# A change to a kernel

A Trainium2 kernel in Tile for eight cores. Each change is traced through the code before it is run; then its result is given, and at the end why.

## The inputs

From the reference program:

~~~python
D_MODEL = 1024
BATCH = 1
SEQ = 1024
DEPTH = 1
N_META = 16
D_MIX = D_MODEL
EPS = 1e-6
DIFF_HEADS = 4
DIFF_QK_DIM = 64
DIFF_V_DIM = 2 * DIFF_QK_DIM
DIFF_WIDTH = DIFF_HEADS * DIFF_V_DIM
ATTN_BLOCK = 128
REL_BUCKETS = 32
REL_MAX_DIST = 128
HGRN_HEADS = 4
HGRN_EXPAND = 128
HGRN_WIDTH = D_MIX - DIFF_WIDTH
HGRN_HEAD_V = HGRN_WIDTH // HGRN_HEADS
HGRN_KDIM = HGRN_HEADS * HGRN_EXPAND
HGRN_CHUNK = 16
COL_SIZES = [DIFF_HEADS * 2 * DIFF_QK_DIM,
             DIFF_HEADS * 2 * DIFF_QK_DIM,
             DIFF_WIDTH,
             HGRN_KDIM,
             HGRN_KDIM,
             HGRN_WIDTH,
             HGRN_WIDTH]
IN_COLS = sum(COL_SIZES)
SPLITS = [int(s) for s in np.cumsum(COL_SIZES)[:-1]]
D_FF = 2816
CONV_WIDTH = 3
kernel_name = "hymba_diffattn_hgrn2_convffn_layer"
_drawn_inputs = setup_float32
def setup_float32(seed: int = 0) -> dict:
    key = jax.random.key(0)
    ks = jax.random.split(key, 17)
    f32 = jnp.float32
    def nrm(k, shape, s):
        return jax.random.normal(k, shape, f32) * s
    def gain(k, shape):
        return 1.0 + 0.02 * jax.random.normal(k, shape, f32)
    return {
        "x": nrm(ks[0], (BATCH, SEQ, D_MODEL), 1.0),
        "meta_tokens": nrm(ks[1], (N_META, D_MODEL), 1.0),
        "rel_bias_table": nrm(ks[2], (REL_BUCKETS, DIFF_HEADS), 0.5),
        "hgrn_lb_logits": nrm(ks[3], (DEPTH + 1, HGRN_KDIM), 0.1),
        "ln_mix_pre": gain(ks[4], (DEPTH, D_MODEL)),
        "ln_mix_post": gain(ks[5], (DEPTH, D_MODEL)),
        "w_in": nrm(ks[6], (DEPTH, D_MODEL, IN_COLS), D_MODEL ** -0.5),
        "diff_lambda": nrm(ks[7], (DEPTH, 4, DIFF_QK_DIM), 0.1),
        "diff_subln": gain(ks[8], (DEPTH, DIFF_V_DIM)),
        "hgrn_gnorm": gain(ks[9], (DEPTH, HGRN_HEAD_V)),
        "w_out": nrm(ks[10], (DEPTH, D_MIX, D_MODEL), D_MIX ** -0.5),
        "ln_ffn_pre": gain(ks[11], (DEPTH, D_MODEL)),
        "ln_ffn_post": gain(ks[12], (DEPTH, D_MODEL)),
        "w_ffn_up": nrm(ks[13], (DEPTH, D_MODEL, 2 * D_FF), D_MODEL ** -0.5),
        "ffn_conv_w": nrm(ks[14], (DEPTH, CONV_WIDTH, 2 * D_FF), CONV_WIDTH ** -0.5),
        "ffn_conv_b": nrm(ks[15], (DEPTH, 2 * D_FF), 0.01),
        "w_ffn_down": nrm(ks[16], (DEPTH, D_FF, D_MODEL), D_FF ** -0.5),
    }
def setup_float32(seed=0):
    import zlib
    import numpy as np
    out = dict(_drawn_inputs(seed))
    spreads = {}
    factors = {'ln_mix_post': 3.299,
     'diff_subln': 4.154,
     'hgrn_gnorm': 5.17,
     'ln_ffn_pre': 3.39,
     'ln_ffn_post': 4.999,
     'ffn_conv_b': 6.939}
    for name, (base, spread) in spreads.items():
        noise = np.random.default_rng([zlib.crc32(name.encode()), seed]).standard_normal(out[name].shape)
        drawn = base * np.exp(spread * noise) if base else spread * noise
        out[name] = __import__('jax').numpy.asarray(drawn.astype(out[name].dtype))
    for name, factor in factors.items():
        out[name] = (out[name] * factor).astype(out[name].dtype)
    return out
def setup_inputs():
    return {k: jnp.asarray(v).astype(jnp.bfloat16) for k, v in setup_float32(0).items()}
~~~

## The kernel

This version passes the check below. Parts that the changes do not touch are left out, as marked.

~~~python
import math
import ml_dtypes
import numpy as np
import concourse.bass as bass
import concourse.tile as tile
from concourse import mybir
from concourse.replica_groups import get_cc_xor_peer_info
BF = mybir.dt.bfloat16
F32 = mybir.dt.float32
I16 = mybir.dt.int16
A = mybir.AluOpType
AF = mybir.ActivationFunctionType
AX = mybir.AxisListType
D = 1024
KT = 8
NM = 16
SEQ = 1024
L = NM + SEQ
FF = 2816
FS = 384
EPS = 1e-6
LAM_INIT = 0.2
CL = 40.0
GROUPS = [list(range(8))]
ORDER = """
hank wl pk:0 pl z1:0 z1:1 lower_bound2 z1a:0 z1a:1 lam2 rbo z2p:0 z2p:1 pq eka:0 z2:0 z3:0 z3a:0 z2:1 z2k:0 zqm z3:1 z3a:1 zq z2k:1 pi mg z4k:0 z4q:0 z3d rc z4k:1 kb:0 kb:1 z4q:1 ei em wl2 ekm pk:1 pg ekb:0 qd k2 k1 ro ekb:1 ekb:1 eka:1 rm:6:1 k3 rm:4:1 eg rm:6:0 z0 xoc k1 rm:6:1 rm:4:1 pv:0 rm:5:1 mm rm:6:0 rm:5:1 mm pt0 rm:5:0 eg sg rm:5:0 rm:4:0 pv:1 rm:7:1 pv:2 sg qb rm:4:0 rm:7:0 mh rm:7:1 mr:1 pv:3 rm:7:0 pt0 rm:2:0 rm:0:0 mr:1 rm:2:0 mh pu z0 ev rm:0:0 sc:0 vtt mq rm:3:0 chain:0 vtt mr:1 mq chain:1 sc:1 sp:1:2 rm:1:0 ms:1 sc:2 sp:1:2 rm:3:0 chain:2 rm:1:0 chain:3 k4 sp:1:1 sp:1:6 se vx sp:1:0 mr:0 ms:1 sg hb sc:3 sp:1:1 sp:1:6 po mr:0 sp:1:0 sp:1:5 mr:0 sp:1:4 sp:1:5 pvs:1 hb ms:0 vx sp:0:0 sp:1:4 sp:0:3 wsc:0 o1 wsc:1 ms:0 sp:0:1 o1 sp:0:0 sp:1:3 sp:0:2 o1 sp:0:3 sp:0:2 sp:0:1 sp:1:3 pvm:1:0 pvs:0 o2v o2 o2 pvm:0:0 pvm:0:1 pvm:0:2 pvm:0:3 sp:1:7 on:0:0 on:0:1 pvm:1:1 pvm:1:2 o3 pvm:1:3 pvm:1:4 sp:1:7 pvm:1:5 pvm:1:6 on:0:0 pvm:1:7 on:1:0 ht on:1:0 on:1:1 ht ot:0:1 ot:0:0 wm:1 ot:1:0 ot:0:0 ot:1:1 ot:0:1 wm:2 wh:0 ot:1:0 ot:1:1 sa wh:1
"""
def input_shard_spec():
    return {}
def _consts():
    ident = np.eye(128, dtype=np.float32).astype(ml_dtypes.bfloat16)
    anti = np.eye(128, dtype=np.float32)[::-1].copy().astype(ml_dtypes.bfloat16)
    d = np.arange(384) - 127
    n = np.maximum(d, 0)
    nf = np.maximum(n, 1).astype(np.float32)
    large = 16 + (np.log(nf / np.float32(16)) / np.float32(math.log(8)) * np.float32(16)).astype(np.int32)
    bucket = np.where(n < 16, n, np.minimum(large, 31))
    oneh = np.zeros((33, 384), np.float32)
    for x in range(384):
        if d[x] < 0:
            oneh[32, x] = -1e30
        else:
            oneh[bucket[x], x] += 1.0
            oneh[31, x] -= 1.0
    oneh = oneh.astype(ml_dtypes.bfloat16)
    leaf = np.triu(np.ones((128, 128), np.int16))
    core = np.zeros((8, 128, 4), np.float32)
    for c in range(8):
        core[c, :, 0] = float(c % 2 == 0)
        core[c, :, 1] = float(c % 2 == 1)
        core[c, :, 2] = float(c < 4)
        core[c, :, 3] = float(c >= 4)
    return ident, anti, oneh, leaf, core
def kernel(tc, ins, outs):
    nc = tc.nc
    V, S, P, T = nc.vector, nc.scalar, nc.gpsimd, nc.tensor
    ident_np, anti_np, oneh_np, leaf_np, core_np = _consts()
    c_ident = nc.inline_tensor(ident_np, name="c_ident")
    c_anti = nc.inline_tensor(anti_np, name="c_anti")
    c_oneh = nc.inline_tensor(oneh_np, name="c_oneh")
    c_leaf = nc.inline_tensor(leaf_np, name="c_leaf")
    c_core = nc.inline_tensor(core_np, name="c_core")
    ET = mybir.EngineType
    pid = nc.partition_id([ET.PE, ET.DVE, ET.Pool])
    head = pid // 2
    par = pid % 2
    fs0 = pid * 256 + pid * 3 // 4 * 128
    fsr = [2 * r + r * 3 // 4 for r in range(8)]
    own = par * 512 + NM
    oth = par * -512 + (NM + 512)
    x2 = ins["x"][0]
    w_in = ins["w_in"][0].rearrange("(k p) c -> p k c", p=128)
    wo_src = ins["w_out"][0].rearrange("(k p) c -> p k c", p=128)
    wu_src = ins["w_ffn_up"][0].rearrange("(k p) c -> p k c", p=128)
    wd_in = ins["w_ffn_down"][0]
    out2 = outs[0][0]
    with (
        tc.sbuf_pool(name="sb", bufs=1) as sb,
        tc.psum_pool(name="psb", bufs=1) as psb,
        tc.tile_pool(name="dr", bufs=1, space=bass.MemoryType.DRAM) as dr,
        tc.manual_schedule(),
    ):
        free = [1]
        def bank_free(*b):
            free[:0] = b
        def bank_take(*b):
            for i in b:
                free.remove(i)
        def bk(i, name):
            return psb.tile([128, 512], F32, name=name, tag=f"b{i}")
        def bkh(i, name):
            return psb.tile([128, 1024], BF, name=name, tag=f"b{i}")
        def nxt():
            b = free.pop(0)
            free.append(b)
            return b
        def ab(name):
            return bk(nxt(), name)
        def abh(name):
            return bkh(nxt(), name)
        def st(shape, dt, name):
            return pool[-1].tile(shape, dt, name=name)
        pool = [sb]
        rS = st([128, 8, 128], BF, "rS")
        rH = st([128, 8, 66], BF, "rH")
        rA = st([128, 8, 130], BF, "rA")
        KP = ((0, 1, 0), (1, 1, 0), (2, 2, 0), (4, 4, 0), (0, 4, 1), (4, 4, 1))
        KX = {(c, k0 + k): (i, k) for i, (k0, n, c) in enumerate(KP) for k in range(n)}
        rX = [st([128, 8, n, 64], BF, f"rX{i}") for i, (_, n, _) in enumerate(KP)]
        rG = [[st([128, 8, 64], BF, f"rG{j}{c}") for c in range(2)] for j in range(3)]
        rO = [st([128, 8, 512], BF, f"rO{j}") for j in range(2)]
        rR = st([128, 8, 128], BF, "rR")
        va_x = st([128, 8, 129], BF, "va_x")
        shared = [va_x[:], rR[:], rS[:], rH[:], rA[:], *[r[:] for r in rX], *[r[:] for q in rG for r in q], *[r[:] for r in rO]]
        ident = st([128, 128], BF, "ident")
        anti = st([128, 128], BF, "anti")
        oneh = st([33, 384], BF, "oneh")
        leaf = st([128, 128], I16, "leaf")
        core = st([128, 4], F32, "core")
        vec1 = st([8, 128], BF, "vec1")
        vec2 = st([4, 128], BF, "vec2")
        vec = st([48, 128], BF, "vec")
        tabx = st([33, 1], BF, "tabx")
        lamv = st([128, 4, 64], BF, "lamv")
        wo = st([128, KT, D], BF, "wo")
        wu = st([128, KT, 2 * FS], BF, "wu")
        xo = st([128, KT, 130], BF, "xo")
        phase_a = tc.sbuf_pool(name="pa", bufs=1)
        pool.append(phase_a.__enter__())
        xT = st([128, KT, L], BF, "xT")
        wf = st([128, KT, 128], BF, "wf")
        wq = st([128, KT, 128], BF, "wq")
        wi = st([128, KT, 128], BF, "wi")
        wg = st([128, KT, 128], BF, "wg")
        wqk = st([128, KT, 128], BF, "wqk")
        wv = st([128, KT, 128], BF, "wv")
        xm = st([16, D], BF, "xm")
        S.dma_start(out=vec1[:], in_=ins["ln_mix_pre"][0].rearrange("(k p) -> k p", p=128))
        S.dma_start(out=ident[:], in_=c_ident[:, :])
        S.dma_start(out=xm[:], in_=ins["meta_tokens"][:, :])
        S.preload_act_table_set("natural_log_exp_and_others")
        SY = nc.sync
        def ldx(k):
            SY.dma_start(out=xT[:, k, NM:L], in_=x2[:, k * 128:(k + 1) * 128], transpose=True)
        for k in range(KT):
            ldx(k)
        spid = SY.partition_id()
        shead = spid // 2
        sfs0 = spid * 256 + spid * 3 // 4 * 128
        SY.dma_start(out=wqk[:, :, 0:64], in_=w_in[:, :, bass.ds(spid * 64, 64)])
        SY.dma_start(out=wqk[:, :, 64:128], in_=w_in[:, :, bass.ds(512 + spid * 64, 64)])
        SY.dma_start(out=wq[:], in_=w_in[:, :, bass.ds(1536 + shead * 128, 128)])
        SY.dma_start(out=wi[:], in_=w_in[:, :, bass.ds(2560 + shead * 128, 128)])
        SY.dma_start(out=wv[:], in_=w_in[:, :, bass.ds(1024 + shead * 128, 128)])
        SY.dma_start(out=wg[:], in_=w_in[:, :, bass.ds(3072 + shead * 128, 128)])
        def ldp(out, src):
            P.dma_start(out=out, in_=src)
        TH = NM + 512
        onesr = st([128, TH], BF, "onesr")
        ones = sb.tile([128, 128], BF, name="ones")
        V.memset(ones[:], 1.0)
        V.memset(onesr[:], 1.0)
        V.memset(tabx[:], 1.0)
        V.memset(vec[:], 0.0)
        ldp(wf[:], w_in[:, :, bass.ds(2048 + head * 128, 128)])
        ldp(oneh[:], c_oneh[:, :])
        ldp(tabx[0:32, :], ins["rel_bias_table"][:, bass.ds(head, 1)])
        ldp(vec2[0:2, :], ins["hgrn_lb_logits"][:, bass.ds(head * 128, 128)])
        ldp(vec2[2:3, :], ins["hgrn_gnorm"][:, :])
        ldp(vec2[3:4, :], ins["diff_subln"][:, :])
        ldp(core[:], c_core[bass.ds(pid, 1), :, :].rearrange("a p c -> (a p) c"))
        ldp(lamv[:].rearrange("p a b -> p (a b)"), ins["diff_lambda"][0].rearrange("a b -> (a b)").partition_broadcast(128))
        onef = st([1, 1], BF, "onef")
        V.memset(onef[:], 1.0)
        epsc = sb.tile([128, 1], F32, name="epsc")
        V.memset(epsc[:], EPS)
        Ab = st([128, 4, 128], BF, "Ab")
        warm = bk(0, "warm")
        for i in range(4):
            T.matmul(warm[:], ones[:], onesr[:, 0:512], start=True, stop=True)
        Am = st([16, 16], BF, "Am")
        stH = st([128, 8, 66], BF, "stH")
        stA = st([128, 8, 130], BF, "stA")
        qT = st([128, L], BF, "qT")
        kT = st([128, L], BF, "kT")
        va_m = st([16, 129], BF, "va_m")
        vown = st([128, 4, 129], BF, "vown")
        rn = st([128, 1], F32, "rn")
        rno = st([128, 4], F32, "rno")
        mxp = st([128, 3, 8], F32, "mxp")
        V.memset(Am[:], 0.0)
        V.memset(va_m[:], 1.0)
        V.memset(mxp[:], -3e38)
        V.memset(rn[:], 0.0)
        P.memset(qT[64:128, :], 0.0)
        P.memset(kT[64:128, :], 0.0)
        P.memset(kT[64:65, :], 1.0)
        V.memset(vown[:, :, 128:129], 1.0)
        with tc.collective(replica_groups=GROUPS, shared_outs=shared, sems=22) as cc:
            sems = list(cc.sems)
            def send_ag(dst, src, pat="R p f -> S p R f"):
                s = sems.pop()
                cc.remote_dma_broadcast_einops(dst, src, remote_sem=s, repeat=pat)
                cc.wait_inc(s, 16, acquire=[dst])
            def send_aa(dst, src):
                s = sems.pop()
                cc.remote_dma_broadcast_einops(dst, src, remote_sem=s, rearrange="R p S f -> S p R f")
                cc.wait_inc(s, 16, acquire=[dst])
            X = {}
            vt1 = sb.tile([128, 8], F32, name="vt1")
            pv = bkh(4, "pv")
            T.transpose(pv[:, 0:8], vec1[:, :], ident[0:8, 0:8])
            V.tensor_copy(vt1[:], pv[:, 0:8])
            for k in range(KT):
                T.transpose(pv[:, 16 + k * 16:16 + (k + 1) * 16], xm[:, k * 128:(k + 1) * 128], ident[0:16, 0:16])
            V.tensor_copy(xT[:, :, 0:NM], pv[:, 16:144].rearrange("p (k t) -> p k t", t=16))
            vt2 = sb.tile([128, 4], F32, name="vt2")
            lbt = st([128, 4], F32, "lbt")
            lb = lbt[:, 2:3]
            def lower_bound():
                pv2 = X["pv2"]
                V.tensor_copy(vt2[:], pv2[:, 0:4])
                V.tensor_tensor(lbt[:, 0:1], vt2[:, 1:2], vt2[:, 0:1], A.subtract)
                V.tensor_scalar(lbt[:, 0:1], lbt[:, 0:1], CL, -CL, A.min, A.max)
            def lower_bound2():
                S.activation(lbt[:, 1:2], lbt[:, 0:1], AF.Exp)
                S.activation(ls[:, 2:4], ls[:, 0:2], AF.Exp)
                V.tensor_scalar(lbt[:, 1:2], lbt[:, 1:2], 1.0, None, A.add)
                V.reciprocal(lbt[:, 2:3], lbt[:, 1:2])
                V.tensor_tensor(lbt[:, 3:4], lbt[:, 2:3], core[:, 0:1], A.mult)
# ... lines 231 to 233 left out
            def lam():
                lv = lamv[:].rearrange("p (a b) c -> p a b c", b=2)
                V.tensor_tensor(lt[:], lv[:, :, 0, :], lv[:, :, 1, :], A.mult)
                V.tensor_reduce(ls[:, 0:2], lt[:], axis=AX.X, op=A.add)
            def lam2():
                V.tensor_tensor(ls[:, 4:5], ls[:, 3:4], ls[:, 2:3], A.subtract)
                V.tensor_scalar(ls[:, 4:5], ls[:, 4:5], -LAM_INIT, None, A.add)
                V.scalar_tensor_tensor(fm[:], ls[:, 4:5], core[:, 1:2], core[:, 0:1], A.mult, A.add)
# ... lines 242 to 247 left out
            for k in range(KT):
                sq = pool[-1].tile([128, L], BF, name="sq", tag="sq", bufs=3)
# ... lines 250 to 303 left out
            G = st([128, TH], F32, "G")
# ... lines 305 to 307 left out
            EQ = st([128, TH], BF, "EQ")
            EK = st([128, TH], BF, "EK")
# ... lines 310 to 313 left out
            QX = st([128, 16, 4, 32], BF, "QX")
# ... lines 315 to 341 left out
            vt = sb.tile([128, 48], F32, name="vt")
            sub8 = sb.tile([128, 1], F32, name="sub8")
            pt = {}
            def tp():
                return pool[-1].tile([128, 128], F32, name="Tp", tag="Tp", bufs=5)
            def proj_own(dst, w):
                for k in range(KT):
                    T.matmul(dst[:], w[:, k, :], xg[:, k, bass.ds(own, 512)], start=k == 0, stop=k == KT - 1)
            def meta(w, m0):
                for k in range(KT):
                    T.matmul(mb[:, m0:m0 + 16], w[:, k, :], xg[:, k, 0:NM], start=k == 0, stop=k == KT - 1,
                             skip_group_check=True)
            def pl():
                T.matmul(psq[1][:], ones[:], sq7[:, 0:512], start=False, stop=True)
            def mg():
                meta(wqk, 64)
                meta(wg, 48)
                for w, c0 in ((wi, 96), (wv, 224)):
                    for k in range(KT):
                        T.matmul(mb[0:16, c0:c0 + 128], xg[:, k, 0:NM], w[:, k, :], start=k == 0, stop=k == KT - 1,
                                 skip_group_check=True)
                T.matmul(mb[0:16, 80:81], rb[:, 0:16], onef[:], start=True, stop=True, skip_group_check=True)
                for b in range(4):
                    T.matmul(mb[:, 81 + b:82 + b], rb[:, NM + b * 128:NM + (b + 1) * 128], onef[:], start=True, stop=True,
                             skip_group_check=True)
            HS = (slice(0, NM + 256), slice(NM + 256, TH))
            HX = (slice(NM, NM + 256), slice(NM + 256, TH))
            def z1(h):
                a, x = HS[h], HX[h]
                V.tensor_tensor(zf[:, x], pf[:, h * 256:h * 256 + 256], rown[:, x], A.mult)
                if h == 0:
                    V.tensor_tensor(zf[:, 0:NM], mb[:, 16:32], rown[:, 0:NM], A.mult)
                V.tensor_scalar(zf[:, a], zf[:, a], -CL, None, A.max)
            def z1a(h):
                a, x = HS[h], HX[h]
                S.activation(ef[:, a], zf[:, a], AF.Exp, scale=-1.0)
                S.activation(l1[:, x], ef[:, x], AF.Ln, bias=1.0)
                S.activation(lf[:, x], ef[:, x], AF.Ln, bias=1.0, scale=lb)
                if h == 0:
                    S.activation(l1[:, 0:NM], ef[:, 0:NM], AF.Ln, bias=1.0, scale=core[:, 0:1])
                    S.activation(lf[:, 0:NM], ef[:, 0:NM], AF.Ln, bias=1.0, scale=lbt[:, 3:4])
            def z2(h):
                a = HS[h]
                V.tensor_tensor_scan(G[:, a], lf[:, a], l1[:, a], 0.0 if h == 0 else G[:, NM + 255:NM + 256], A.add, A.subtract)
            def z2p(h):
                a = HS[h]
                P.tensor_tensor(kk[:, a], lf[:, a], l1[:, a], A.subtract)
            def z2k(h):
                a = HS[h]
                S.activation(kk[:, a], kk[:, a], AF.Exp)
                S.activation(kk[:, a], kk[:, a], AF.Identity, bias=-1.0)
            def z3(h):
                a, x = HS[h], HX[h]
                V.tensor_tensor(Dl[:, x].rearrange("p (c t) -> p c t", t=32), Gc[:, 8 * h:8 * h + 8, :],
                                Gc[:, 8 * h:8 * h + 8, 15:16].to_broadcast([128, 8, 32]), A.subtract)
                if h == 0:
                    V.tensor_scalar(Dl[:, 0:NM], G[:, 0:NM], G[:, 7:8], None, A.subtract)
            def z3a(h):
                a = HS[h]
                S.activation(EK[:, a], Dl[:, a], AF.Exp, scale=-1.0)
                S.activation(EQ[:, a], Dl[:, a], AF.Exp)
            def hank():
                pbk = X["pbk"]
                vrow = st([1, 384], BF, "vrow")
                V.tensor_copy(vrow[:], pbk[0:1, 0:384])
                vdr = dr.tile([1, 384], BF, name="vdr")
                P.dma_start(out=vdr[:], in_=vrow[:])
                va_ = vdr[:]
                SY.dma_start(out=hk[:], in_=bass.AP(tensor=va_.tensor, offset=va_.offset, ap=[[1, 128], [1, 256]]))
            def wl():
                for k in range(0, KT, 2):
                    k_ = (k + 4) % 8
# ... lines 414 to 423 left out
            Gm = Gc[:, :, 15]
            def z3d():
                Gb = Gc[:, :, 15].rearrange("p (b j) -> p b j", j=4)
                V.tensor_tensor(P5[:, 0, :].rearrange("p (b j) -> p b j", j=4), Gb[:, :, 3:4].to_broadcast([128, 4, 4]), Gb, A.subtract)
                V.tensor_scalar(P5[:, 1, 0:4], Gm[:, 0:4], G[:, 7:8], None, A.subtract)
                V.tensor_tensor(P5[:, 1, 4:16].rearrange("p (b j) -> p b j", j=4), Gb[:, 1:4, :],
                                Gb[:, 0:3, 3:4].to_broadcast([128, 3, 4]), A.subtract)
                V.tensor_tensor(dend[:], G[:, TH - 1:TH], Gm[:, 15:16], A.subtract)
                for d in range(1, 4):
                    P.tensor_tensor(P5[:, 1 + d, d:16], Gm[:, d:16], Gm[:, 0:16 - d], A.subtract)
                S.activation(P5[:, 0:2, :], P5[:, 0:2, :], AF.Exp)
                S.activation(dend[:], dend[:], AF.Exp)
                S.activation(P5[:, 2:5, :], P5[:, 2:5, :], AF.Exp)
            def kb(h):
                cs = slice(8 * h, 8 * h + 8)
                V.tensor_tensor(klB[:, h * 256:h * 256 + 256].rearrange("p (c t) -> p c t", t=32),
                                kl[:, NM + h * 256:NM + h * 256 + 256].rearrange("p (c t) -> p c t", t=32),
                                P5[:, 0, cs].unsqueeze(2).to_broadcast([128, 8, 32]), A.mult)
            def qd():
                for d in range(1, 4):
                    f = P5[:, 1 + d, :].rearrange("p (b j) -> p b j", j=4)[:, :, d:4].unsqueeze(3).to_broadcast([128, 4, 4 - d, 32])
                    P.tensor_tensor(QXb[:, :, 0:4 - d, d, :], QXb[:, :, d:4, 0, :], f, A.mult)
            def qb():
                P.tensor_tensor(qB[:].rearrange("p (c t) -> p c t", t=32), QX[:, :, 0, :],
                                P5[:, 1, :].unsqueeze(2).to_broadcast([128, 16, 32]), A.mult)
            def ro():
                S.activation(roth[:], psq[1][:], AF.Ln, bias=epsc[:], scale=1.0 / D)
                S.activation(roth[:], roth[:], AF.Exp, scale=-0.5)
            def rbo():
                P.tensor_copy(rb[:, 0:TH], rown[0:1, :])
            def pq():
                X["pq"] = bk(4, "pq")
                proj_own(X["pq"], wq)
                meta(wq, 32)
            def zq():
                sc = -(128.0 ** -0.5)
                V.scalar_tensor_tensor(qh[:, NM:TH], X["pq"][:], sc, rown[:, NM:TH], A.mult, A.mult)
            def zqm():
                V.scalar_tensor_tensor(qh[:, 0:NM], mb[:, 32:48], -(128.0 ** -0.5), rown[:, 0:NM], A.mult, A.mult)
            def z4k(h):
                a = HS[h]
                V.scalar_tensor_tensor(kl[:, a], EK[:, a], 1e30, kk[:, a], A.min, A.mult)
            def z4q(h):
                x = HX[h]
                V.scalar_tensor_tensor(QX[:, 8 * h:8 * h + 8, 0, :], EQ[:, x].rearrange("p (c t) -> p c t", t=32), 1e30,
                                       qh[:, x].rearrange("p (c t) -> p c t", t=32), A.min, A.mult)
                if h == 0:
                    V.scalar_tensor_tensor(qlm[:], EQ[:, 0:NM], 1e30, qh[:, 0:NM], A.min, A.mult)
            def z0():
                S.activation(E0[:], G[:, NM:TH], AF.Exp)
                yield
                P.tensor_tensor(q0[:], qh[:, NM:TH], E0[:], A.mult)
            def pi():
                X["pi"] = bk(6, "pi")
                for b in range(4):
                    for k in range(KT):
                        T.matmul(X["pi"][:, b * 128:(b + 1) * 128], xg[:, k, bass.ds(par * 512 + (NM + b * 128), 128)],
                                 wi[:, k, :], start=k == 0, stop=k == KT - 1)
            def em():
                S.activation(va_m[:, 0:128], mb[0:16, 224:352], AF.Copy, scale=rn[0:16, 0:1])
                S.copy(zg[:, 0:NM], mb[:, 48:64])
            def wl2():
                for h_ in range(2):
                    SY.dma_start(out=wu[:, :, h_ * FS:(h_ + 1) * FS], in_=wu_src[:, :, bass.ds(sfs0 + h_ * FF, FS)])
            def ei():
                S.activation(vm[:], mb[0:16, 96:224], AF.Copy, scale=rn[0:16, 0:1])
                for b in range(4):
                    S.activation(vh[:, b, :], X["pi"][:, b * 128:(b + 1) * 128], AF.Copy, scale=rno[:, b:b + 1])
            def pg():
                X["pg"] = bk(7, "pg")
                proj_own(X["pg"], wg)
            def eg():
                S.copy(zg[:, NM:TH], X["pg"][:])
                bank_free(7)
                yield
                P.tensor_tensor(zg[:], zg[:], rown[:], A.mult)
            def sg():
                V.tensor_scalar(zc[:], zg[:], -CL, None, A.max)
                yield
                S.activation(zc[:], zc[:], AF.Exp, scale=-1.0)
                S.activation(zc[:], zc[:], AF.Ln, bias=1.0)
                S.activation(zc[:], zc[:], AF.Exp, scale=-1.0)
                yield
                P.tensor_tensor(zg[:], zg[:], zc[:], A.mult)
            def k1():
                pk = bkh(3, "pk")
                for b in range(4):
                    T.transpose(pk[:, b * 128:(b + 1) * 128], klB[:, b * 128:(b + 1) * 128], ident[:])
                T.transpose(pk[0:16, 512:640], kl[:, 0:NM], ident[:])
                yield
                V.tensor_copy(klT[:], pk[:, 0:512].rearrange("p (b c) -> p b c", c=128))
                V.tensor_copy(klm[:], pk[0:16, 512:640])
            def k2():
                pa = X["pa"] = bk(4, "pa")
                T.matmul(pa[:], zer[:], xg[:, 0, 0:512], start=True, stop=False, skip_group_check=True)
                for c in range(16):
                    b, j = c // 4, c % 4
                    T.matmul(pa[j * 32:(j + 1) * 32, c * 32:(b + 1) * 128], kl[:, NM + c * 32:NM + c * 32 + 32],
                             QX[:, c, 0:4 - j, :].rearrange("p d t -> p (d t)"), start=False, stop=c == 15, skip_group_check=True)
            def k3():
                V.copy_predicated(Ab[:], leaf[:].unsqueeze(1).to_broadcast([128, 4, 128]),
                                  X["pa"][:].rearrange("p (b t) -> p b t", t=128))
                bank_free(4)
            def k4():
                V.copy_predicated(Am[:], leaf[0:16, 0:16], X["pam"][0:16, 128:144])
            def pt0():
                X["pam"] = bk(6, "pam")
                T.matmul(X["pam"][0:16, 128:144], kl[:, 0:NM], qlm[:], start=True, stop=True)
                T.matmul(X["pam"][:, 256:384], klm[:], vm[:], start=True, stop=True)
                yield
                X["Tp", 0] = tp()
                V.tensor_copy(X["Tp", 0][:], X["pam"][:, 256:384])
            def pu():
                X["pu"] = bk(5, "pu")
                for b in range(4):
                    T.matmul(X["pu"][:, b * 128:(b + 1) * 128], klT[:, b, :], vh[:, b, :], start=True, stop=True)
            def chain(b):
                Tn = X["Tp", b + 1] = tp()
                V.scalar_tensor_tensor(Tn[:], X["Tp", b][:], P5[:, 1, 4 * b + 3:4 * b + 4], X["pu"][:, b * 128:(b + 1) * 128], A.mult, A.add)
            def sc(b):
                S.copy(Sc[:, b, :], X["Tp", b][:])
            def se():
                V.tensor_scalar(Se[:], X["Tp", 4][:], dend[:], None, A.mult)
                send_ag(rS[:], Se[:])
            def po():
                po, pom = X["po"], X["pom"] = bk(5, "po"), bk(6, "pom")
                T.matmul(pom[:, 0:16], vm[:], Am[:], start=True, stop=True)
                for b in range(4):
                    T.matmul(po[:, b * 128:(b + 1) * 128], vh[:, b, :], Ab[:, b, :], start=b == 0, stop=False, skip_group_check=True)
                    T.matmul(po[:, b * 128:(b + 1) * 128], Sc[:, b, :], qB[:, b * 128:(b + 1) * 128],
                             start=False, stop=False, skip_group_check=True)
            def o1():
                po, pom = X["po"], X["pom"]
                V.tensor_scalar(S0[:], rS[:, bass.ds(head * 2, 1), :].rearrange("p a c -> p (a c)"), core[:, 1:2], None, A.mult)
                yield
                T.matmul(po[:], S0[:], q0[:], start=False, stop=True, skip_group_check=True)
                yield
                S.activation(osq[:, 0:NM], pom[:, 0:NM], AF.Square)
                S.activation(osq[:, NM:TH], po[:], AF.Square)
            def o2():
                pom = X["pom"]
                pn = ab("pn")
                T.matmul(pom[:, 16:32], ones[:], osq[:, 0:NM], start=True, stop=True)
                T.matmul(pn[:], ones[:], osq[:, NM:TH], start=True, stop=True)
                yield
                S.activation(rh[:, 0:NM], pom[:, 16:32], AF.Ln, bias=epsc[:], scale=1.0 / 128)
                S.activation(rh[:, NM:TH], pn[:], AF.Ln, bias=epsc[:], scale=1.0 / 128)
                S.activation(rh[:], rh[:], AF.Exp, scale=-0.5)
            def o2v():
                gn = vt2[:, 2:3]
                V.scalar_tensor_tensor(zg[:, 14:16], X["pom"][:, 14:16], gn, zg[:, 14:16], A.mult, A.mult)
                V.scalar_tensor_tensor(zg[:, NM:TH], X["po"][:], gn, zg[:, NM:TH], A.mult, A.mult)
            def o3():
                V.tensor_tensor(stH[:, :, 0:2], zg[:, 14:16].unsqueeze(1).to_broadcast([128, 8, 2]),
                                rh[:, 14:16].unsqueeze(1).to_broadcast([128, 8, 2]), A.mult)
                V.tensor_tensor(stH[:, :, bass.ds(par * -2 + 2, 64)], zg[:, NM:TH].rearrange("p (b t) -> p b t", t=64),
                                rh[:, NM:TH].rearrange("p (b t) -> p b t", t=64), A.mult)
                send_aa(rH[:], stH[:])
            def xc(b):
                return slice(NM + b * 128, NM + (b + 1) * 128)
            def pk(i):
                X["pqk", i] = bk(i, "pqk")
                for k in range(KT):
                    T.matmul(X["pqk", i][:], wqk[:, k, :], xg[:, k, bass.ds((own, oth)[i], 512)],
                             start=k == 0, stop=k == KT - 1)
            def rc():
                V.tensor_copy(rno[:], mb[:, 81:85])
                V.tensor_copy(rn[0:16, 0:1], mb[0:16, 80:81])
            def eka(i):
                r_ = rown[:, NM:TH] if i == 0 else roth[:]
                V.scalar_tensor_tensor(qT[0:64, bass.ds((own, oth)[i], 512)], X["pqk", i][0:64, :], 0.125, r_[0:64, :], A.mult, A.mult)
            def ekb(i):
                r_ = rown[:, NM:TH] if i == 0 else roth[:]
                if i:
                    S.copy(tk[64:128, 0:512], X["pqk", i][64:128, :])
                    yield
                    P.tensor_tensor(kT[0:64, bass.ds(oth, 512)], tk[64:128, 0:512], r_[64:128, :], A.mult)
                    return
                V.tensor_tensor(kT[0:64, bass.ds((own, oth)[i], 512)], X["pqk", i][64:128, :], r_[64:128, :], A.mult)
            def ekm():
                V.scalar_tensor_tensor(qT[0:64, 0:NM], mb[0:64, 64:80], 0.125, rown[0:64, 0:NM], A.mult, A.mult)
                V.tensor_tensor(kT[0:64, 0:NM], mb[64:128, 64:80], rown[64:128, 0:NM], A.mult)
            def pv(b4):
                if b4 == 0:
                    X["pvx"] = bk(0, "pvx")
                for k in range(KT):
                    T.matmul(X["pvx"][:, b4 * 128:(b4 + 1) * 128], xg[:, k, bass.ds(par * 512 + (NM + b4 * 128), 128)], wv[:, k, :],
                             start=k == 0, stop=k == KT - 1)
            def ev():
                for b in range(4):
                    S.activation(vown[:, b, 0:128], X["pvx"][:, b * 128:(b + 1) * 128], AF.Copy, scale=rno[:, b:b + 1])
                bank_free(0)
            def vx():
                sem = sems.pop()
                V.tensor_copy(va_x[:, bass.ds(par * 4, 4), :], vown[:])
                yield
                for arm in tc.SwitchCoreId([mybir.EngineType.Pool], n=128):
                    c4 = 4 * (arm.logical % 2)
                    peer = get_cc_xor_peer_info(arm.logical, 1, node_id_4=arm.node_id_4)
                    frm = get_cc_xor_peer_info(arm.logical ^ 1, 1, node_id_4=arm.node_id_4)
                    cc.remote_dma(va_x[:, c4:c4 + 4, :], vown[:], remote_sem=sem, pid=peer.peer_pid,
                                  routing_id=peer.peer_routing_id, dma_engine_mask=peer.peer_dma_mask)
                    cc.wait_inc(sem, bin(frm.peer_dma_mask).count("1"), acquire=[va_x[:, 4 - c4:8 - c4, :]])
            def mm():
                psm = ab("psm")
                for j in range(8):
                    T.matmul(psm[:, j * 16:(j + 1) * 16], qT[:, xc(j)], kT[:, 0:NM], start=True, stop=j > 0)
                    if j == 0:
                        T.matmul(psm[:, 0:16], hk[:, 128:256], anti[:, 112:128], start=False, stop=True)
                T.matmul(psm[0:2, 256:272], qT[:, 14:16], kT[:, 0:NM], start=True, stop=False)
                T.matmul(psm[0:2, 256:272], hk[:, 14:16], anti[:, 0:16], start=False, stop=True)
                yield
                V.tensor_reduce(mxp[:, 2, :], psm[:, 0:128].rearrange("p (j t) -> p j t", t=16), axis=AX.X, op=A.max)
                V.tensor_reduce(mxh[:], psm[0:2, 256:272], axis=AX.X, op=A.max)
                V.tensor_scalar(negh[:], mxh[:], -1.0, None, A.mult)
            def rm(j, pc):
                n = min(4, j + 1 - pc * 4) * 128
                sn = ab("sn")
                T.matmul(sn[:, 0:n], qT[:, xc(j)], kT[:, NM + pc * 512:NM + pc * 512 + n], start=True, stop=False, skip_group_check=True)
                if pc == j // 4:
                    o = (j % 4) * 128
                    T.matmul(sn[:, o:o + 128], hk[:, 0:128], anti[:], start=False, stop=j % 4 == 0, skip_group_check=True)
                if j > 0 and pc == (j - 1) // 4:
                    o = ((j - 1) % 4) * 128
                    T.matmul(sn[:, o:o + 128], hk[:, 128:256], anti[:], start=False, stop=True, skip_group_check=True)
                yield
                V.tensor_reduce(mxp[:, pc, j:j + 1], sn[:, 0:n], axis=AX.X, op=A.max)
            def mr(hf):
                hs = slice(hf * 4, hf * 4 + 4)
                V.tensor_tensor(mxp[:, 0, hs], mxp[:, 0, hs], mxp[:, 2, hs], A.max)
                if hf:
                    V.tensor_tensor(mxp[:, 0, hs], mxp[:, 0, hs], mxp[:, 1, hs], A.max)
                V.tensor_scalar(negm[:, hs], mxp[:, 0, hs], -1.0, None, A.mult)
                yield
                pmr = ab("pmr")
                for j4 in range(4):
                    T.matmul(pmr[0:1, j4 * 128:(j4 + 1) * 128], negm[:, hf * 4 + j4:hf * 4 + j4 + 1], ident[:], start=True, stop=True)
                yield
                S.copy(qT[64:65, NM + hf * 512:NM + (hf + 1) * 512], pmr[0:1, :])
            def mh():
                pmh = ab("pmh")
                T.matmul(pmh[0:1, 0:2], negh[:], ident[0:2, 0:2], start=True, stop=True)
                yield
                S.copy(qT[64:65, 14:16], pmh[0:1, 0:2])
            def scores(hf, kb, dst):
                jb = max(kb, 4 * hf)
                n = (4 * hf + 4 - jb) * 128
                T.matmul(dst[:, 0:n], kT[:, xc(kb)], qT[:, NM + jb * 128:NM + jb * 128 + n], start=True, stop=False, skip_group_check=True)
                if kb >= 4 * hf:
                    T.matmul(dst[:, 0:128], anti[:], hk[:, 0:128], start=False, stop=False, skip_group_check=True)
                if jb <= kb + 1 < 4 * hf + 4:
                    o = (kb + 1 - jb) * 128
                    T.matmul(dst[:, o:o + 128], anti[:], hk[:, 128:256], start=False, stop=True, skip_group_check=True)
                yield
                p_ = st([128, n], BF, f"pt{hf}_{kb}")
                S.activation(p_[:], dst[:, 0:n], AF.Exp)
                pt[hf, kb] = (p_, jb)
            def ms(hf):
                q0c = NM + hf * 512
                pst = ab("pst")
                T.matmul(pst[0:16, 0:512], kT[:, 0:NM], qT[:, q0c:q0c + 512], start=True, stop=hf == 1, skip_group_check=True)
                if hf == 0:
                    T.matmul(pst[0:16, 0:128], anti[:, 112:128], hk[:, 128:256], start=False, stop=True, skip_group_check=True)
                yield
                S.activation(ptm[:, 2 + hf * 512:2 + (hf + 1) * 512], pst[0:16, 0:512], AF.Exp)
            def mq():
                pst = ab("pst")
                T.matmul(pst[0:16, 0:2], kT[:, 0:NM], qT[:, 14:16], start=True, stop=False)
                T.matmul(pst[0:16, 0:2], anti[:, 0:16], hk[:, 14:16], start=False, stop=True)
                yield
                S.activation(ptm[:, 0:2], pst[0:16, 0:2], AF.Exp)
            def sp(hf, kb):
                return scores(hf, kb, ab("st_"))
            def pvs(hf):
                if hf == 0:
                    bank_take(0, 4)
                for g in range(2):
                    X["ob", hf, g] = bk(((0, 4), (2, 3))[hf][g], "ob")
                for j in range(4 * hf, 4 * hf + 4):
                    o = X["ob", hf, (j // 2) % 2][:, (j % 2) * 129:(j % 2) * 129 + 129]
                    T.matmul(o, ptm[:, 2 + j * 128:2 + (j + 1) * 128], va_m[:], start=j % 2 == 0, stop=False, skip_group_check=True)
            def pvm(hf, kb):
                for j in range(max(kb, 4 * hf), 4 * hf + 4):
                    o = X["ob", hf, (j // 2) % 2][:, (j % 2) * 129:(j % 2) * 129 + 129]
                    p_, jb = pt[hf, kb]
                    T.matmul(o, p_[:, (j - jb) * 128:(j - jb + 1) * 128], va_x[:, kb, :], start=False, stop=kb == j,
                             skip_group_check=True)
            def on(hf, g):
                obv = X["ob", hf, g][:, 0:258].rearrange("p (b c) -> p b c", c=129)
                j0 = 4 * hf + 2 * g
# ... lines 714 to 721 left out
                if hf == 0:
                    bank_free((0, 4)[g])
            def ot(hf, g):
                ptr = abh("ptr")
                for j2 in range(2):
                    T.transpose(ptr[:, j2 * 128:(j2 + 1) * 128], oT[:, 4 * hf + 2 * g + j2, :], ident[:])
                yield
                dst = stA[:, 4 * g:4 * g + 4, 2 + 64 * hf:66 + 64 * hf]
                src = ptr[:, 0:256].rearrange("p (b t) -> p b t", t=64)
                if g == 0:
                    S.activation(dst, src, AF.Copy, scale=fm[:])
                else:
                    V.tensor_scalar(dst, src, fm[:], None, A.mult)
            def hb():
                obh = ab("obh")
                T.matmul(obh[0:2, 0:129], ptm[:, 0:2], va_m[:], start=True, stop=True)
                yield
                V.reciprocal(li[0:2, 8:9], obh[0:2, 128:129])
                V.tensor_scalar(ohh[:], obh[0:2, 0:128], li[0:2, 8:9], None, A.mult)
            def ht():
                ptr = abh("ptr")
                T.transpose(ptr[:, 0:2], ohh[:], ident[0:2, 0:2])
                yield
                V.tensor_scalar(stA[:, :, 0:2], ptr[:, 0:2].unsqueeze(1).to_broadcast([128, 8, 2]), fm[:], None, A.mult)
            def sa():
                send_aa(rA[:], stA[:])
            def vtt():
                pvb = abh("pvb")
                T.transpose(pvb[:, 0:48], vec[:, :], ident[0:48, 0:48])
                yield
                V.tensor_copy(vt[:], pvb[:, 0:48])
                V.tensor_scalar(sub8[:], vt2[:, 3:4], 1.0 - LAM_INIT, None, A.mult)
            def wsc(h):
                for k in range(4 * h, 4 * h + 4):
                    V.tensor_scalar(wu[:, k, :], wu[:, k, :], vt[:, 8 + k:9 + k], None, A.mult)
            def wm(n):
                w_ = ab("wm")
                for _ in range(n):
                    T.matmul(w_[:], ones[:], wo[:, 4, 0:512], start=True, stop=True)
            def xoc():
                P.tensor_copy(xo[:, :, 0:2], xT[:, :, NM - 2:NM])
                for c in range(2):
                    P.tensor_copy(xo[:, :, 2 + 64 * c:66 + 64 * c], xT[:, :, bass.ds(pid * 64 + (NM + 512 * c), 64)])
            rHf = rH[:].rearrange("p a t -> p (a t)")
            def pmx_sl(i):
                return X["pmx"][i // 3][:, (i % 3) * 130:(i % 3) * 130 + 130]
            def wh(h):
                if h == 0:
                    bank_take(4)
                    X["pmx"] = [bk(2 + i, "pmx") for i in range(3)]
                for i in range(8):
                    T.matmul(pmx_sl(i), wo[:, 4 + h, i * 128:(i + 1) * 128],
                             rHf[:, 132 * h:132 * h + 130],
                             start=h == 0 and i % 3 == 0, stop=False, skip_group_check=True)
# ... lines 776 to 789 left out
            def load_wd(j, lo=0, hi=8):
                for r in rs_[j]:
                    if not lo <= r < hi:
                        continue
                    q = (fsr[r] + j) * 128
                    SY.dma_start(out=wd[j][:, r, :], in_=wd_in[q:q + 128, :])
# ... lines 796 to 802 left out
            for g in range(2):
# ... lines 804 to 807 left out
                T.matmul(pd[:, 0:260], ones[:], ods[:, gs, :], start=True, stop=True)
                wh(2 + g)
                S.activation(rd[:, gs, :], pd[:, 0:260].rearrange("p (a t) -> p a t", t=130), AF.Ln,
                             bias=epsc[:], scale=1.0 / 128)
# ... lines 812 to 833 left out
            def colnorm(src, name, dt, bank):
                pn_ = bk(bank, name)
                for i in range(8):
                    T.matmul(pn_[:, 0:130], ones[:], src[:, i, :], start=i == 0, stop=i == 7)
                r_ = st([128, 130], F32, name + "r")
                S.activation(r_[:], pn_[:, 0:130], AF.Ln, bias=epsc[:], scale=1.0 / D)
                ro = st([128, 130], dt, name + "o")
                S.activation(ro[:], r_[:], AF.Exp, scale=-0.5)
                return ro
            r1 = colnorm(msq, "n1", BF, 0)
            def mt(t):
                j, up = t // 2, t % 2
                return up * FS + j * 128, 128
# ... lines 847 to 859 left out
            def wm2(n):
                for _ in range(n):
                    T.matmul(warm[:], ones[:], wo[:, 4, 0:512], start=True, stop=True)
            phl = bk(7, "phl")
            uu = [st([128, 2 + SEQ], BF, f"u{t}") for t in range(6)]
            def hln(k):
                for t in range(6):
                    o = mt(t)[0]
                    T.matmul(phl[:, 2 * t:2 * t + 2], wu[:, k, o:o + 128], h2[:, k, 0:2],
                             start=k == 0 and t == 0, stop=k == 7, skip_group_check=True)
# ... lines 870 to 876 left out
            def hT(q0):
                for q in range(q0, q0 + 4):
                    T.transpose(ph[:, q * 128:(q + 1) * 128], h2[:, q, 2:130], ident[:])
# ... lines 880 to 884 left out
            def mid():
                r2 = colnorm(hsq, "n2", BF, 4)
                hln(5)
                hln(6)
                hln(7)
                for t in range(6):
                    V.tensor_tensor(uu[t][:, 0:2], phl[:, 2 * t:2 * t + 2], r2[:, 0:2], A.mult)
                send_ag(rR[:], r2[:, 2:130])
                S.preload_act_table_set("gelu_apprx_tanh_and_others")
                for j in range(3):
                    V.tensor_copy(wd[j][0:1, 5 if j == 0 else 1, 0:1], r2[0:1, 0:1])
                    load_wd(j, 5 if j == 0 else 0)
            def conv_cols(t):
                j, up = t // 2, t % 2
                b0 = 16 + 12 * up + j
                return [vt[:, b0 + 3 * i:b0 + 3 * i + 1] for i in range(3)], vt[:, b0 + 9:b0 + 10]
            def rhs(k, c):
                i, q = KX[c, k]
                return rX[i][:, :, q, :]
# ... lines 904 to 910 left out
            def up_mm(ts, c):
                for t in ts:
                    pus[t, c] = bk(ubank[t], "pu")
                for k in range(KT):
                    for t in ts:
                        o, n = mt(t)
                        T.matmul(pus[t, c][0:n, :], wu[:, k, o:o + n], rhs(k, c), start=k == 0, stop=k == KT - 1)
                    if c == 0 and ts[0] == 0 and k == 1:
                        mid()
            def up_a(t, c):
                j, up = t // 2, t % 2
                o, n = mt(t)
                tap, b_ = conv_cols(t)
                pu = pus[t, c]
                b0 = 2 + c * 512
                us = uu[t][0:n, b0:b0 + 512].rearrange("p (r f) -> p r f", f=64)
                rr = rR[0:n, :, 64 * c:64 + 64 * c]
                if c == 1 and t > 3:
                    V.tensor_tensor(us, pu[0:n, :].rearrange("p (r f) -> p r f", f=64), rr, A.mult)
                else:
                    S.activation(uu[t][0:n, b0:b0 + 512], pu[0:n, :], AF.Copy)
                    P.tensor_tensor(us, us, rr, A.mult)
            def up_b(t, c):
                j, up = t // 2, t % 2
                o, n = mt(t)
                tap, b_ = conv_cols(t)
                u = uu[t]
                b0 = 2 + c * 512
                ac = pool[-1].tile([128, 512], F32, name="ac", tag="ac", bufs=3)
                S.activation(ac[0:n, :], u[0:n, b0:b0 + 512], AF.Identity, bias=b_, scale=tap[2])
                cv = pus[t, c, 0] = pool[-1].tile([128, 512], BF, name="cv", tag="cv", bufs=3)
                V.scalar_tensor_tensor(ac[0:n, :], u[0:n, b0 - 1:b0 + 511], tap[1], ac[0:n, :], A.mult, A.add)
                V.scalar_tensor_tensor(cv[0:n, :], u[0:n, b0 - 2:b0 + 510], tap[0], ac[0:n, :], A.mult, A.add)
            def up_c(t, c):
                j = t // 2
                if t % 2:
                    V.tensor_tensor(stG[j][c][:].rearrange("p a t -> p (a t)"), pus[t, c, 0][:, :],
                                    gel[j][:, c * 512:(c + 1) * 512], A.mult)
            def up_d(t, c):
                j = t // 2
                if t % 2:
                    send_aa(rG[j][c][:], stG[j][c][:])
                else:
                    S.activation(gel[j][:, c * 512:(c + 1) * 512], pus[t, c, 0][:, :], AF.Gelu_apprx_tanh)
            groups = [([0, 1, 2, 3], 0), ([4, 5], 0)] + [([t], 1) for t in range(6)]
            late = []
            def advance(nxt_):
                late.insert(0, nxt_)
                if nxt_:
                    up_a(*nxt_)
                if len(late) > 2 and late[2]:
                    up_c(*late[2])
                if len(late) > 1 and late[1]:
                    up_b(*late[1])
                if len(late) > 2 and late[2]:
                    up_d(*late[2])
# ... lines 967 to 979 left out
            def down(c, j):
                if j == 0:
                    py[c] = [bk(b, "py") for b in ((4, 7), (0, 1))[c]]
                order = [(r, i) for r in rs_[j] for i in range(8)]
                if c == 1 and j == 2:
                    order.sort(key=lambda q: q[1] // 4)
                for r, i in order:
                    if True:
                        T.matmul(py[c][i // 4][:, (i % 4) * 64:(i % 4) * 64 + 64], wd[j][:, r, i * 128:(i + 1) * 128],
                                 rG[j][c][:, r, :], start=j == 0 and r == 0 and i % 4 == 0, stop=j == 2 and r == 7,
                                 skip_group_check=True)
            def square(c):
                def pb(b):
                    return py[c][b][:, 0:256].rearrange("p (i t) -> p i t", t=64)
                for b in range(2):
                    is_ = slice(4 * b, 4 * b + 4)
                    S.activation(ysq[c][:, is_, :], pb(b), AF.Square)
                    V.tensor_tensor(yg[c][:, is_, :], pb(b), vt[:, 40 + 4 * b:44 + 4 * b].unsqueeze(2).to_broadcast([128, 4, 64]),
                                    A.mult)
# ... lines 999 to 1043 left out
~~~

## The check

Each version is built for the chip and then run in the instruction-level simulator with its race detector on. The run must end, and the outputs must be finite and agree with the reference within bounds. A version can fail by a data race, a semaphore race, a deadlock, NaN or inf, wrong values, a read of memory that it has not written, or a refusal by the build. The simulator fills memory that was never written with NaN and refuses most reads of bytes that still belong to an earlier tile. Tile gives a tile its slot at its first write; tiles of one tag take their slots in the order in which the code first writes them, while other ready work may be reordered; a deadlock over slots is found when the kernel is built.

## Change 1, to the kernel above

~~~diff
--- before.py
+++ after.py
@@ -23,7 +23,7 @@
 CL = 40.0
 GROUPS = [list(range(8))]
 ORDER = """
-hank wl pk:0 pl z1:0 z1:1 lower_bound2 z1a:0 z1a:1 lam2 rbo z2p:0 z2p:1 pq eka:0 z2:0 z3:0 z3a:0 z2:1 z2k:0 zqm z3:1 z3a:1 zq z2k:1 pi mg z4k:0 z4q:0 z3d rc z4k:1 kb:0 kb:1 z4q:1 ei em wl2 ekm pk:1 pg ekb:0 qd k2 k1 ro ekb:1 ekb:1 eka:1 rm:6:1 k3 rm:4:1 eg rm:6:0 z0 xoc k1 rm:6:1 rm:4:1 pv:0 rm:5:1 mm rm:6:0 rm:5:1 mm pt0 rm:5:0 eg sg rm:5:0 rm:4:0 pv:1 rm:7:1 pv:2 sg qb rm:4:0 rm:7:0 mh rm:7:1 mr:1 pv:3 rm:7:0 pt0 rm:2:0 rm:0:0 mr:1 rm:2:0 mh pu z0 ev rm:0:0 sc:0 vtt mq rm:3:0 chain:0 vtt mr:1 mq chain:1 sc:1 sp:1:2 rm:1:0 ms:1 sc:2 sp:1:2 rm:3:0 chain:2 rm:1:0 chain:3 k4 sp:1:1 sp:1:6 se vx sp:1:0 mr:0 ms:1 sg hb sc:3 sp:1:1 sp:1:6 po mr:0 sp:1:0 sp:1:5 mr:0 sp:1:4 sp:1:5 pvs:1 hb ms:0 vx sp:0:0 sp:1:4 sp:0:3 wsc:0 o1 wsc:1 ms:0 sp:0:1 o1 sp:0:0 sp:1:3 sp:0:2 o1 sp:0:3 sp:0:2 sp:0:1 sp:1:3 pvm:1:0 pvs:0 o2v o2 o2 pvm:0:0 pvm:0:1 pvm:0:2 pvm:0:3 sp:1:7 on:0:0 on:0:1 pvm:1:1 pvm:1:2 o3 pvm:1:3 pvm:1:4 sp:1:7 pvm:1:5 pvm:1:6 on:0:0 pvm:1:7 on:1:0 ht on:1:0 on:1:1 ht ot:0:1 ot:0:0 wm:1 ot:1:0 ot:0:0 ot:1:1 ot:0:1 wm:2 wh:0 ot:1:0 ot:1:1 sa wh:1
+hank wl pk:0 pl z1:0 z1:1 lower_bound2 z1a:0 z1a:1 lam2 rbo z2p:0 z2p:1 pq eka:0 z2:0 z3:0 z3a:0 z2:1 z2k:0 zqm z3:1 z3a:1 zq z2k:1 pi mg z4k:0 z4q:0 z3d rc z4k:1 kb:0 kb:1 z4q:1 ei em wl2 ekm pk:1 pg ekb:0 qd k2 k1 ro ekb:1 ekb:1 eka:1 rm:6:1 k3 eg rm:4:1 rm:6:0 z0 xoc k1 rm:6:1 rm:4:1 pv:0 rm:5:1 mm rm:6:0 rm:5:1 mm pt0 rm:5:0 eg sg rm:5:0 rm:4:0 pv:1 rm:7:1 pv:2 sg qb rm:4:0 rm:7:0 mh rm:7:1 pv:3 rm:7:0 pt0 rm:2:0 rm:0:0 mr:1 rm:2:0 mh pu mr:1 z0 ev rm:0:0 sc:0 vtt mq rm:3:0 chain:0 vtt mr:1 mq chain:1 sc:1 sp:1:2 rm:1:0 sc:2 sp:1:2 ms:1 rm:3:0 chain:2 rm:1:0 chain:3 k4 sp:1:1 sp:1:6 se vx sp:1:0 mr:0 ms:1 sg hb sc:3 sp:1:1 sp:1:6 po mr:0 sp:1:0 sp:1:5 mr:0 sp:1:4 sp:1:5 pvs:1 ms:0 hb vx sp:0:0 sp:1:4 sp:0:3 wsc:0 o1 o1 wsc:1 ms:0 sp:0:1 sp:0:0 sp:1:3 sp:0:2 o1 sp:0:3 sp:0:2 sp:0:1 sp:1:3 pvm:1:0 pvs:0 o2v o2 o2 pvm:0:0 pvm:0:1 pvm:0:2 pvm:0:3 sp:1:7 on:0:0 on:0:1 pvm:1:1 pvm:1:2 o3 pvm:1:3 pvm:1:4 sp:1:7 pvm:1:5 pvm:1:6 on:0:0 pvm:1:7 on:1:0 ht on:1:0 on:1:1 ot:0:1 ot:0:0 wm:1 ot:1:0 ht ot:0:0 ot:1:1 ot:0:1 wm:2 wh:0 ot:1:0 ot:1:1 sa wh:1
 """
 def input_shard_spec():
     return {}
~~~

### Trace

1. One hunk, all in ORDER. No buffer, shape or semaphore line changes. Moves:
- first `eg` goes ahead of `rm:4:1` (bank 7, `zg`).
- `mr:1` part 1 goes after `rm:7:0` part 2 (`mxp`, `negm`), and part 2 goes after `mh` part 2 and `pu` (a free-list bank).
- first `ms:1` goes after `sc:2` and `sp:1:2` part 2.
- `ms:0` part 1 goes ahead of `hb` part 2.
- `o1` part 2 directly follows part 1.
- `ht` part 2 goes after `ot:1:0` part 1.

2. Bank rotation up to `mh`. `nxt` pops the head and appends it. From `free = [1]`: `rm:6:1` takes 1; `k3` makes [4,1]; `eg` makes [7,4,1]; `rm:4:1` takes 7; `rm:6:0` takes 4; `rm:5:1` takes 1 after `rm:6:1` was reduced; `mm` takes 7 after `rm:4:1` was reduced. Then `rm:5:0` 4, `rm:4:0` 1, `rm:7:1` 7, `rm:7:0` 4, `mh` 1. Each earlier tile's reader is already written. Bank 7's old tile is read by `S.copy(zg[:, NM:TH], X["pg"][:])`, now written just before. Left-out lines could hold further `bank_free` calls; the printed ones give this list.

3. Does moving `mr:1` upset the maxima? It reads `mxp[:, 0:3, 4:8]`. `rm:4..7` in both pieces and `mm` part 2 now all precede it. Previously `rm:7:0` reduced after part 1, so column 7's shift lacked piece 0; now it is complete. `rm:2:0` and `rm:0:0` write columns 2 and 0, which are disjoint. The three calls remain three: vector work, matmuls into `pmr`, `S.copy` to `qT[64:65,...]`. Row 64 must be zero during `rm` and `mm`: all matmuls for j=4..7 and `mm` precede part 3, and `sp:1:2`, the first to need it, follows. The values hold.

4. Rotation continued: `rm:2:0` 7, `rm:0:0` 4, `mr:1` 1 (`mh` was read just before), `ev` frees 0, giving [0,7,4,1]. `vtt` 0, `mq` 7, `rm:3:0` 4, `sp:1:2` 1, `rm:1:0` 0, `ms:1` 7 after `mq` part 2, `sp:1:1` 4, `sp:1:6` 1, `sp:1:0` 0, `hb` 7, `mr:0` 4, `sp:1:5` 1, `sp:1:4` 0. Left: [7,4,1,0]. No overlap so far.

5. `ms:0` now pops 7 while `obh` in bank 7 has its readers `V.reciprocal(li[0:2, 8:9], obh[0:2, 128:129])` and the following scale still unwritten. Deadlock? The tensor engine's `ms:0` matmul must wait for two vector instructions. Those need only `hb`'s matmul, earlier on the tensor queue, and vector work written before `ms:0`. The wait on `rS` in `o1` comes later on the vector queue. No edge returns to `ms:0`, so there is no cycle.

6. Does Tile accept a slot whose old reader is written later? The old order does it: replayed there, `mh` took 1, and `mr:1` part 2 popped 1 again ahead of `S.copy(qT[64:65, 14:16], ...)`. `wh:0` also writes bank 4 by `bk(2 + i, "pmx")` before `ot:1:1` part 2. Releases follow all accessors, so the wait is placed on the later reader.

7. After it: `sp:0:0` 4, `sp:0:3` 1, `sp:0:1` 0, `sp:1:3` 7 after `ms:0` part 2, `sp:0:2` 4. `bank_take(0, 4)` leaves [1,7], as in the old order. `ptm` is written by `ms:1` before `pvs:1` and by `ms:0` before `pvs:0`.

8. `o1` part 2 makes the tensor queue wait for `S0`, hence for the remote `rS`, before `sp:0:1`. Could cores wait on one another? Each core's `send_ag(rS[:], Se[:])` in `se` and its inputs `chain:3`, `pu` come earlier, so no sender depends on the waiting matmul. `po` has opened its group, and `q0` is complete from `z0`.

9. `ht` takes 0, `ot:0:1` 4, `ot:0:0` 1, `wm:1` 7, `ot:1:0` 0, with `ht`'s vector read next in the text. This read needs only `ht`'s transpose, `fm` and earlier vector work; again acyclic. (Part of `on` is left out; its frees are in the same order as before.) `stA` columns 0:2 are still written before `sa`.

10. `sc:2` reads `Tp` 2, written by `chain:1`; five tiles on `bufs=5`. Order of `sems.pop` is unchanged.

11. Riskiest is `ms:0` over `obh`, closed by the two vector reads depending on nothing later than `hb`'s matmul. Nothing found points to a failure; a pass is forecast, with residual doubt about left-out frees.

Verdict before the run: it passes the check (chance of passing: 90 in 100).

### Result

The version passed the check.

## Why change 1 passed

A near version deadlocked:

~~~text
concourse.bass_interp.DeadlockException: Deadlock detected!
Tile sn_601 (needed by I-602, InstMatmult from kernel.py::642) is waiting for a slot of tag 'b1' of pool 'psb' (bufs=1); all of that tag's slots are held by pqk_551.
If the tiles on a line above must be live at the same time, raise bufs= for their tag or give some of them another tag.
Core 0, ins I-603, InstMatmult from kernel.py::645 deadlocked waiting for instruction I-602, InstMatmult from kernel.py::642 to start in instruction I-603
Core 0, ins I-604, InstTensorScalarPtr from kernel.py::594 deadlocked waiting for instruction I-602, InstMatmult from kernel.py::642 to complete in instruction I-604
[cut]
~~~

From that version to this one:

~~~diff
--- before.py
+++ after.py
@@ -24,5 +24,5 @@
 GROUPS = [list(range(8))]
 ORDER = """
-hank wl pk:0 pl z1:0 z1:1 lower_bound2 z1a:0 z1a:1 lam2 rbo z2p:0 z2p:1 pq eka:0 z2:0 z3:0 z3a:0 z2:1 z2k:0 zqm z3:1 z3a:1 zq z2k:1 pi mg z4k:0 z4q:0 z3d rc z4k:1 kb:0 kb:1 z4q:1 ei em wl2 ekm pk:1 pg ekb:0 qd k2 k1 ro ekb:1 ekb:1 rm:4:1 eka:1 rm:6:1 k3 eg rm:6:0 z0 xoc k1 rm:6:1 rm:4:1 pv:0 rm:5:1 mm rm:6:0 rm:5:1 mm pt0 rm:5:0 eg sg rm:5:0 rm:4:0 pv:1 rm:7:1 pv:2 qb rm:4:0 sg rm:7:0 mh rm:7:1 pv:3 rm:7:0 pt0 rm:2:0 rm:0:0 mr:1 rm:2:0 mh pu mr:1 z0 ev rm:0:0 sc:0 vtt mq rm:3:0 chain:0 vtt mr:1 mq chain:1 sc:1 sp:1:2 rm:1:0 ms:1 sc:2 sp:1:2 rm:3:0 chain:2 rm:1:0 chain:3 k4 sp:1:1 sp:1:6 se vx sp:1:0 mr:0 ms:1 sg hb sc:3 sp:1:1 sp:1:6 po mr:0 sp:1:0 sp:1:5 mr:0 sp:1:4 sp:1:5 pvs:1 hb ms:0 vx sp:0:0 sp:1:4 sp:0:3 wsc:0 o1 o1 wsc:1 ms:0 sp:0:1 sp:0:2 sp:0:0 sp:1:3 o1 sp:0:3 sp:0:2 sp:0:1 sp:1:3 pvm:1:0 pvs:0 o2v o2 o2 pvm:0:0 pvm:0:1 pvm:0:2 pvm:0:3 sp:1:7 on:0:0 on:0:1 pvm:1:1 pvm:1:2 o3 pvm:1:3 pvm:1:4 sp:1:7 pvm:1:5 pvm:1:6 on:0:0 pvm:1:7 on:1:0 ht on:1:0 on:1:1 ot:0:1 ot:0:0 wm:1 ot:1:0 ht ot:0:0 ot:1:1 ot:0:1 wm:2 wh:0 ot:1:0 ot:1:1 sa wh:1
+hank wl pk:0 pl z1:0 z1:1 lower_bound2 z1a:0 z1a:1 lam2 rbo z2p:0 z2p:1 pq eka:0 z2:0 z3:0 z3a:0 z2:1 z2k:0 zqm z3:1 z3a:1 zq z2k:1 pi mg z4k:0 z4q:0 z3d rc z4k:1 kb:0 kb:1 z4q:1 ei em wl2 ekm pk:1 pg ekb:0 qd k2 k1 ro ekb:1 ekb:1 eka:1 rm:6:1 k3 eg rm:4:1 rm:6:0 z0 xoc k1 rm:6:1 rm:4:1 pv:0 rm:5:1 mm rm:6:0 rm:5:1 mm pt0 rm:5:0 eg sg rm:5:0 rm:4:0 pv:1 rm:7:1 pv:2 sg qb rm:4:0 rm:7:0 mh rm:7:1 pv:3 rm:7:0 pt0 rm:2:0 rm:0:0 mr:1 rm:2:0 mh pu mr:1 z0 ev rm:0:0 sc:0 vtt mq rm:3:0 chain:0 vtt mr:1 mq chain:1 sc:1 sp:1:2 rm:1:0 sc:2 sp:1:2 ms:1 rm:3:0 chain:2 rm:1:0 chain:3 k4 sp:1:1 sp:1:6 se vx sp:1:0 mr:0 ms:1 sg hb sc:3 sp:1:1 sp:1:6 po mr:0 sp:1:0 sp:1:5 mr:0 sp:1:4 sp:1:5 pvs:1 ms:0 hb vx sp:0:0 sp:1:4 sp:0:3 wsc:0 o1 o1 wsc:1 ms:0 sp:0:1 sp:0:0 sp:1:3 sp:0:2 o1 sp:0:3 sp:0:2 sp:0:1 sp:1:3 pvm:1:0 pvs:0 o2v o2 o2 pvm:0:0 pvm:0:1 pvm:0:2 pvm:0:3 sp:1:7 on:0:0 on:0:1 pvm:1:1 pvm:1:2 o3 pvm:1:3 pvm:1:4 sp:1:7 pvm:1:5 pvm:1:6 on:0:0 pvm:1:7 on:1:0 ht on:1:0 on:1:1 ot:0:1 ot:0:0 wm:1 ot:1:0 ht ot:0:0 ot:1:1 ot:0:1 wm:2 wh:0 ot:1:0 ot:1:1 sa wh:1
 """
 def input_shard_spec():
~~~

`free = [1]` while bank 1 still holds `pk:1`'s tile, `bk(i, "pqk")`. The first `ab("sn")` reuses that bank. Here, as in the passing kernel, `eka:1` comes before `rm:6:1`, so the last reader of that tile is written before the reuse. The moved `rm:4:1` then takes bank 7: `eg` writes `S.copy(zg[:, NM:TH], X["pg"][:])` before `bank_free(7)`.

The near version put `rm:4:1` ahead of `eka:1`, so it popped bank 1. The message names the slot half: `sn_601` waits for `b1`, held by `pqk_551`. The tile is not released until `eka:1` has read it. `eka:1` also writes `qT`, which `rm:4:1`'s matmul `qT[:, xc(j)]` reads, so it waits for that matmul. I-604 waiting for I-602 to complete is this pair: `rm:4:1` issues two matmuls, I-602 and I-603, and counting back through the printed lines from `rm`'s matmul at 642 puts line 594 at `eka`'s `scalar_tensor_tensor`. That is a cycle. The diff also moves `sg`, `ms:1`, `ms:0` and `sp:0:2`; all of them come after I-604 in the order, and the lines of the message shown name none of them.

The deciding rule comes from the message and from how Tile releases a tile: a slot passes on only after all accessors of its tile. A later reader is harmless only if it does not wait for the new user.

`ms:0` over `obh` meets that test: `hb` part 2 writes `li` and `ohh`, while the `ms:0` matmuls read `kT`, `qT`, `anti` and `hk`. `ht` part 2 meets it too: it writes `stA`, while the transposes of `ot:1:0` read `oT` and `ident`.

The trace in hindsight. The outcome rests mainly on steps 2, 4 and 7, whose bank lists recount correctly, and on steps 5 and 9, which test the newly late readers, the pair in `hb` and the one in `ht`, for a cycle.

There is a gap: step 2 says "`rm:6:1` takes 1" without naming `pqk` in bank 1 or its reader `eka:1`. Step 6's "the wait is placed on the later reader" is true but not sufficient: in the near version exactly that wait closed a cycle, because the reader also waited for the new matmul.

Step 9 rests on left-out lines of `on` for its frees. The pass settles the doubts about `ms:0` and `ht` in the simulator; a chip was not run.

To carry over. When an order list moves a step that takes a rotating PSUM bank, replay the free list. If the bank's old tile is read later in the text, check whether that reader writes anything the new matmul reads.
